# A change to a kernel

A Trainium2 kernel in Tile. Each change is traced through the code before it is run; then its result is given, and at the end why.

## The inputs

From the reference program:

~~~python
D_MODEL = 1024
BATCH = 1
SEQ = 256
DEPTH = 1
SB_HEADS = 8
SB_HEAD_DIM = 64
MLA_HEADS = 8
QK_NOPE_DIM = 64
QK_ROPE_DIM = 32
V_HEAD_DIM = 64
Q_LORA_RANK = 256
KV_LORA_RANK = 128
SB_WIDTH = SB_HEADS * SB_HEAD_DIM
MLA_WIDTH = MLA_HEADS * V_HEAD_DIM
D_MIX = SB_WIDTH + MLA_WIDTH
IN_COLS = 3 * SB_WIDTH + Q_LORA_RANK + KV_LORA_RANK + QK_ROPE_DIM
D_FF = 2816
CONV_WIDTH = 3
PLE_DIM = 256
Q_BLOCK = 128
ROPE_THETA = 10000.0
NORM_EPS = 1e-6
MAX_POS_OFFSET = 4096
CHUNK = 64
D_MIX_2 = D_MODEL
C_CONV = D_MIX_2 // 4
CONV_WIDTH_2 = 31
N_HEADS = 8
HEAD_DIM = 64
D_ATT = N_HEADS * HEAD_DIM
D_Q_LAT = 256
D_KV_LAT = 128
IDX_HEADS = 8
IDX_DIM = 64
TOPK_MAX = 256
C_POOL = D_MIX_2 // 4
POOL_WINDOWS = (2, 4, 8, 16)
POOL_GROUP = C_POOL // 4
N_GROUPS = 4
EXPERTS_PER_GROUP = 8
N_EXPERTS = N_GROUPS * EXPERTS_PER_GROUP
D_EXPERT = 512
MOE_BLOCK = 128
EPS = 1e-6
IN_SPLITS = (C_CONV, C_CONV, D_Q_LAT, D_KV_LAT, IDX_HEADS * IDX_DIM, IDX_DIM, IDX_HEADS, C_POOL)
def setup_inputs(seed=0):
    out = dict(first_inputs(seed))
    for name, value in second_inputs(seed + 1).items():
        if name != "x":
            out[name + "_2"] = value
    return out
def setup_inputs(seed=0):
    import zlib
    import numpy as np
    out = dict(_drawn_inputs(seed))
    spreads = {}
    factors = {'conv_b': 6.183,
     'g_ple_gate': 5.526,
     'b_ple_gate': 8.0,
     'norm1_g_2': 8.0,
     'conv_b_2': 52.749,
     'conv_ln_g_2': 8.0,
     'conv_ln_b_2': 50.986,
     'q_norm_g_2': 8.0,
     'kv_norm_g_2': 8.0,
     'w_uq_2': 3.159,
     'w_uk_2': 3.061,
     'pool_scale_2': 5.623,
     'norm2_g_2': 5.33,
     'router_g_b_2': 8.0,
     'router_e_b_2': 8.0}
    for name, (base, spread) in spreads.items():
        noise = np.random.default_rng([zlib.crc32(name.encode()), seed]).standard_normal(out[name].shape)
        drawn = base * np.exp(spread * noise) if base else spread * noise
        out[name] = __import__('jax').numpy.asarray(drawn.astype(out[name].dtype))
    for name, factor in factors.items():
        out[name] = (out[name] * factor).astype(out[name].dtype)
    return out
~~~

## The kernel

This version passes the check below. Parts that the changes do not touch are left out, as marked.

~~~python
import math
from contextlib import ExitStack, nullcontext
import numpy as np
import concourse.bass as bass
import concourse.tile as tile
from concourse import mybir
from concourse._compat import with_exitstack
F32 = mybir.dt.float32
F32R = mybir.dt.float32r
BF16 = mybir.dt.bfloat16
I32 = mybir.dt.int32
AF = mybir.ActivationFunctionType
# ... lines 13 to 16 left out
P = 128
D = 1024
KC = D // P
SEQ = 256
NB = SEQ // P
# ... lines 22 to 24 left out
NEG = -1e30
GONE = -3e38
ROPE = 32
N_EXP = 32
HID = 512
CAP = 32
CONV2 = 31
N_A = 5
N_B = 3
N_C = 3
# ... lines 35 to 41 stand in the diff
N_MP = 8
# ... lines 43 to 49 stand in the diff
PLE_LATE = 1
ORDER1 = 'qk2 z1 z0 la0 z2 la1 z3 v0 c0 mb ln0 c3 ln1 mw c1 lt0 p0 c2 p1 lt1 qk1 qr0 mq qr1 p2 qT0 qk3 kv p3 qT1 z6 sc0 z4 sc1 z7 z5 ma c6 c4 v1 c7 c5 gr em p6 F F p4 p7 p5 pT1 pT0 ss o0 o1 xa0 so0 xa1 wo2 wo3 so1 of x40 x50 x60 x70 yf0 x41 x51 fc wg x61 x71 yf1 F F F hF0 F F F hF1'
FM = 4
N_M1 = 8
N_M0 = 8
M_AT = (21,)
ORD = 'G0 g0 r0 G1 n0 g1 r1 F2 t0 k0 F2 q0 n1 t1 k1 q1'
EARLY = {}
RSQ_POOL = 1
# ... lines 59 to 61 left out
def block_pair_kernel(ctx, tc, A, out, dbg=None):
    nc = tc.nc
    V, G, T = nc.vector, nc.gpsimd, nc.tensor
# ... lines 65 to 73 left out
    S = Scalar()
    ctx.enter_context(tc.manual_schedule(engines={PE}))
    def pool(name, bufs=1, stack=ctx, **kw):
        return stack.enter_context(tc.tile_pool(name=name, bufs=bufs, reuse_waits="tile", **kw))
    cp = pool("const")
# ... lines 79 to 82 left out
    wr = pool("wr", 3)
    wsp = pool("wsp", 4)
    front = ExitStack()
    jkp = pool("jk", 1, front)
    first = ExitStack()
    tp = pool("tp", 5, first)
    bcp = pool("bc", 3, first)
    plp = pool("pl", 1, first)
    H2 = [slice(0, 512), slice(512, 1024)]
# ... lines 92 to 94 left out
    def act_set(name, late=False):
        ins = nc.scalar.preload_act_table_set(name).ins
        for u in tabled["users"] + ([i.ins for i in S.latest] if late else []):
            tc.add_manual_dep(ins, u.name, NOSYNC, reason="table set")
        tabled["set"], tabled["users"] = ins, []
    def act(dst, src, func, **kw):
        a = S.activation(dst, src, func, **kw)
        if func not in ANY_SET:
            tc.add_manual_dep(a.ins, tabled["set"].name, NOSYNC, reason="table set")
            tabled["users"].append(a.ins)
# ... lines 105 to 108 left out
    TB = [slice(b * P, (b + 1) * P) for b in range(NB)]
    TBQ = [slice(c * P, (c + 1) * P) for c in range(4)]
    def bank(name):
        return psp.tile([P, 512], F32, tag="b", name=name)
    def tmp(name, cols=D, dt=F32):
        return tp.tile([P, D], dt, tag="t", name=name)[:, :cols]
# ... lines 115 to 120 left out
    def halves2(t):
        return [t[:, D * i:D * i + D] for i in range(2)]
    def halves(t):
        return [t[:, h] for h in H2]
    def bct(name):
        return bcp.tile([P, D], F32, tag="bc", name=name)
    def row_bc(src, n=D, name="bc"):
# ... lines 128 to 130 left out
    def dump(name, b, t):
        if dbg is not None and name in dbg:
            nc.sync.dma_start(dbg[name][0, TB[b], :], t)
    x = [xp.tile([P, D], F32, name=f"x{b}") for b in range(NB)]
    cols = cp.tile([P, P], F32, name="cols")
    load(cols, A["cols"])
    act_set("silu_and_others")
    def cv(nm, i, ps=slice(0, P)):
        return cols[ps, COL[nm] + i:COL[nm] + i + 1]
    jp = cp.tile([P, P], I32, name="jp")
    G.iota(jp, pattern=[[1, P]], base=0, channel_multiplier=-1)
    ident = cp.tile([P, P], F32, name="ident")
    V.tensor_scalar(ident, jp, 0.0, None, op0=ALU.is_equal)
    nhalf = cp.tile([P, 2], F32, name="nhalf")
    V.memset(nhalf, -0.5)
    eps_t = cp.tile([P, 1], F32, name="eps_t")
    V.memset(eps_t, EPS)
    ones = cp.tile([P, P], F32, name="ones")
    V.memset(ones, 1.0)
    negu = plp.tile([P, P], F32, name="negu")
    V.tensor_scalar(negu, jp, 0.0, -1.0, op0=ALU.is_le, op1=ALU.mult)
    negones = plp.tile([P, P], F32, name="negones")
    V.memset(negones, -1.0)
    mean512 = cp.tile([P, 1], F32, name="mean512")
    V.memset(mean512, 1.0 / 512)
# ... lines 156 to 169 stand in the diff
    V.tensor_scalar(before, jp, 0.0, None, op0=ALU.is_gt)
    def after(ins, *others):
        for o in others:
            tc.add_manual_dep(ins.ins, o.ins.name, NOSYNC, reason="order")
    EE = G if RSQ_POOL else V
    def rsq(ms, name, cols=1, dst=None, eps=EPS):
        e = small(f"ep_{name}", cols)
        if len(ms) == 2:
            EE.tensor_scalar(e, ms[0], ms[1], eps, op0=ALU.add, op1=ALU.add)
        else:
            EE.tensor_scalar(e, ms[0], eps, None, op0=ALU.add)
        r = dst if dst is not None else small(f"rs_{name}", cols)
        G.tensor_tensor(r, e, nhalf[:, :cols], op=ALU.pow)
        return r
    def rsq_psum(ms, name, cols=1):
        e, r = small(f"ep_{name}", cols), small(f"rs_{name}", cols)
        act(e, ms, AF.Identity, bias=eps_t)
        G.tensor_tensor(r, e, nhalf[:, :cols], op=ALU.pow)
        return r
    def meansq(src, n, name, first=()):
        ss = small(f"ss_{name}")
        cols = src.shape[-1]
        junk = jkp.tile([P, D], BF16, tag="junk", name=f"junk_{name}")
        i = act(junk[:, :cols], src, AF.Square, scale=n ** -0.5, accum_out=ss)
        if first:
            after(i, *first)
            first[:] = [i]
        return ss
    def evac_split(dst, src):
        return S.copy(dst[0], src), V.tensor_sub(dst[1], src, dst[0].bitcast(F32))
    def pair_tile(name):
        return (ap_.tile([P, KC, SEQ], F32R, tag="ah", name=name + "_h"),
                ap_.tile([P, KC, SEQ], F32R, tag="al", name=name + "_l"))
    def norm_y(xb, gain, name, add=None, dst=None):
        r = rsq([meansq(xb[:, h], D, f"{name}{i}") for i, h in enumerate(H2)], name)
        y = dst if dst is not None else tmp(f"y_{name}")
        for i, h in enumerate(H2):
            if gain is None:
# ... lines 208 to 210 left out
            if add is not None:
                V.tensor_add(y[:, h], y[:, h], add[i])
        return y
    def to_T(y, dst, b, name):
        for q in range(2):
            pt = bank(f"pt_{name}_{q}")
            for i in range(4):
                T.transpose(pt[:, i * P:(i + 1) * P], y[:, (4 * q + i) * P:(4 * q + i + 1) * P], ident)
            evac_split([d[:, 4 * q:4 * q + 4, TB[b]] for d in dst], pt.rearrange("p (c t) -> p c t", c=4))
    def mm3(o, l, r, start, stop):
        T.matmul(o, l[0], r[0], start=start, stop=False, skip_group_check=True)
        T.matmul(o, l[0], r[1], start=False, stop=False, skip_group_check=True)
        T.matmul(o, l[1], r[0], start=False, stop=stop, skip_group_check=True)
    def split(raw, name, shape, gain=None, eng=V, first=(), home=None, cuts=(0, None)):
        n = math.prod(shape)
        vs = []
        t_ = (home or wsp).tile([P, 2048], F32R, tag="mt" if home else "w", name=f"{name}_w")
        for i in range(2):
            v = t_[:, 1024 * i:1024 * i + n]
            if len(shape) == 2:
                v = v.rearrange("p (a b) -> p a b", a=shape[0])
            elif len(shape) == 3:
                v = v.rearrange("p (a b c) -> p a b c", a=shape[0], b=shape[1])
            vs.append(v)
        if gain is None:
            for c in (slice(*cuts[i:i + 2]) for i in range(len(cuts) - 1)):
                hi = S.copy(vs[0][:, c], raw[:, c])
                lo = eng.tensor_tensor(vs[1][:, c], raw[:, c], vs[0][:, c].bitcast(F32), op=ALU.subtract)
                for i, l in zip((hi, lo), first):
                    after(i, *l)
                    l[:] = [i]
        else:
            act(vs[0], raw, AF.Copy, scale=gain)
            V.scalar_tensor_tensor(vs[1], raw, gain, vs[0].bitcast(F32), op0=ALU.mult, op1=ALU.subtract)
        return vs
    def raw_tile(name):
        return wr.tile([P, 2048], F32, tag="raw", name=name)
    def packed(nm, i, n, off=0):
        a_ = A[nm]
        w_ = a_.shape[-1]
        return bass.AP(tensor=a_.tensor, offset=a_.offset + i * P * w_ + off, ap=[[w_, P], [1, n]])
    def raw_pk(nm, i, shape, name, parts=1):
        n = math.prod(shape)
        t = raw_tile(name)[:, :n]
        m = n // parts
        for j in range(parts):
            load(t[:, j * m:j * m + m], packed(nm, i, m, j * m))
        if len(shape) == 2:
            return t.rearrange("p (a b) -> p a b", a=shape[0])
        return t.rearrange("p (a b c) -> p a b c", a=shape[0], b=shape[1])
    def raw_rows(nm, i, name):
        return raw_pk(nm, i, (2, D), name)
    def tok_split(raw, n, name):
        return [split(raw[:, 4 * q:4 * q + 4, :], f"{name}_{q}", (4, n)) for q in range(2)]
# ... lines 265 to 267 left out
    def tok_unit(raw, n, outs, hT, name):
        half = tok_split(raw, n, name)
        for b in range(NB):
            tok_block(half, outs[b], hT, b)
    def ch_unit(raw, o, hT, name, n=P, w=None, first=(), ks_=(range(KC),)):
        if w:
            for ks in ks_:
                for i, j in ((0, 0), (0, 1), (1, 0)):
                    for k in ks:
                        T.matmul(o, w[i][:, k, :], hT[j][:, k, :], start=(i == j == k == 0),
                                 stop=(i == 1 and k == KC - 1), skip_group_check=True)
            return
        w = split(raw, name, (KC, n), first=first)
        for k in range(KC):
            mm3(o, [t[:, k, :] for t in w], [t[:, k, :] for t in hT], k == 0, k == KC - 1)
    def row_unit(w, l, accs, first, last):
        for n in range(2):
            mm3(accs[n], l, [t[:, H2[n]] for t in w], first, last)
# ... lines 286 to 294 left out
    ahead = {("qk", 2): raw_pk("w_in_c", 2, (2, KC, P), "r_qk2", parts=2)}
    for b in range(NB):
        load(x[b], A["x"][0, TB[b], :])
    ahead["lat", 0] = raw_pk("w_in_t", 2, (KC, 256), "r_lat0")
    w0, queue = [], [[], []]
    for q in range(2):
        if q:
            w0.append(split(raw0[:, 0], "w_qk0", (KC, P), first=queue, cuts=(0, 4, 8)))
        ks = range(4 * q, 4 * q + 4)
        his = [act(hT[0][:, k], xT[q][:, k % 4], AF.Copy, scale=cv("g_pre_mix", k)) for k in ks]
        los = [V.scalar_tensor_tensor(hT[1][:, k], xT[q][:, k % 4], cv("g_pre_mix", k), hT[0][:, k].bitcast(F32),
                                      op0=ALU.mult, op1=ALU.subtract) for k in ks]
# ... lines 307 to 310 left out
    w0.append(split(raw0[:, 1], "w_qk1", (KC, P), first=queue))
    r1, eps1 = [cp.tile([P, NB], F32, name=nm) for nm in ("r1", "eps1")]
    at = ExitStack()
    atp = pool("att", 1, at)
    mqp = pool("mq", 2, at, side="right")
    wk = pool("attw", 2, at)
    def w2k(n, name):
        return wk.tile([P, 512], F32, tag="w2k", name=name)[:, :n]
    def w1a(n, name):
        return wk.tile([P, SEQ], F32, tag="w1a", name=name, bufs=6)[:, :n]
    HALF = [slice(0, 64), slice(64, P)]
    qz = [atp.tile([P, 2, SEQ], F32, name=f"qz{par}") for par in range(2)]
    for par in range(2):
        G.memset(qz[par][HALF[1 - par]], 0.0)
# ... lines 325 to 327 left out
    def qk_mm(u, j):
        if u not in raws:
            raws[u] = ahead.pop(("qk", u), None) or raw_pk("w_in_c", u, (2, KC, P), f"r_qk{u}")
        o = pqk[u, j] = bank(f"pqk{2 * u + j}")
        ch_unit(raws[u][:, j], o[:, :SEQ], hT, f"w_qk{2 * u + j}", w=w0[j] if u == 0 else None,
                first=queue if (u, j) == (2, 0) else (),
                ks_=(range(4), range(4, KC)) if (u, j) == (0, 0) else (range(KC),))
    def qk_ev(u):
        for j in range(2):
            o, c = pqk.pop((u, j)), 2 * u + j
            if c < 4:
                for q_, rs in zip(qz, HALF):
                    V.scalar_tensor_tensor(q_[rs, c % 2, :], o[rs, :SEQ], 0.125, r1_bc[rs], op0=ALU.mult, op1=ALU.mult)
# ... lines 341 to 347 left out
    def v_proj(u):
        raw = raw_pk("w_in_t", u, (KC, 256), f"r_v{u}")
        o = [bank(f"pv{u}_{b}") for b in range(NB)]
        tok_unit(raw, 256, [t[:, :256] for t in o], hT, f"w_v{u}")
# ... lines 352 to 384 left out
        t_ = p_.tile([P, 2048], F32, tag="mt", name=f"r_mod{r}{k}")
# ... lines 386 to 413 left out
        for r, k, t_, h in [dve_ready.pop(0) for _ in range(min(n, len(dve_ready)))]:
# ... lines 415 to 426 left out
    def mod_rows(r, *before):
        after(V.tensor_add(mrow[r], mbank[r], mrow[r]), *before)
        if r != 1:
            nm, p0 = (A["norm1_g_2"], 64) if r == 0 else (A["norm2_g_2"], 0)
# ... lines 431 to 457 left out
        V.tensor_scalar(n_, n_, MAGIC, None, op0=ALU.add)
        V.tensor_scalar(n_, n_, MAGIC, None, op0=ALU.subtract)
# ... lines 460 to 463 left out
        V.tensor_scalar(r_, r_, shift, math.pi, op0=ALU.add, op1=ALU.min)
# ... lines 465 to 467 left out
    def rope(dst, src, b, heads, name, order="p h i -> p h i"):
# ... lines 469 to 474 left out
        first, second = [[t[:, :, a, :].rearrange(order, **({"r": 2} if "r)" in order else {})) for t in m] for a in range(2)]
# ... lines 476 to 480 left out
        G.affine_select(v, v, pattern=[[0, 2], [1, P]], compare_op=ALU.is_gt, fill=0.0, base=0, channel_multiplier=-1)
# ... lines 482 to 487 left out
        t_ = wk.tile([P, 384], F32, tag="sbt", name=f"sbt{h}", bufs=5)
        act(t_, z[:, :384], AF.Abs)
        act(t_, t_, AF.Exp, scale=-1.0)
        act(t_, t_, AF.Ln, bias=1.0)
# ... lines 492 to 502 left out
    def sb_pv(h):
        c, rs = h // 2, slice(64 * (h % 2), 64 * (h % 2) + 64)
# ... lines 505 to 525 left out
        raw = ahead.pop(("lat", i), None)
# ... lines 527 to 535 left out
    HALF = [slice(0, 64), slice(64, P)]
    lnt = {}
    def lat_norm(b):
        e1 = eps1[:, b:b + 1]
# ... lines 540 to 550 left out
    def lat_T(b):
# ... lines 552 to 557 left out
        for par in range(2):
            rs = HALF[1 - par]
# ... lines 560 to 623 left out
    def heads_of(i):
        par, m = i // 2, i % 2
# ... lines 626 to 629 left out
    def scores(b, q, k, name):
        n = (b + 1) * P
        ps_ = [bank(f"sc_{name}{i}") for i in range(4)]
        for h in range(8):
            par, c = h % 2, h // 2
            T.matmul(score_at(ps_, h, n), q(par, c)[:, TB[b]], k(par, c)[:, :n], start=(c // 2 == 0), stop=True,
                     skip_group_check=True)
# ... lines 637 to 639 left out
    def softmax(ps_, b, scale, bias, ess, name):
        n = (b + 1) * P
        per = 8 // (b + 1)
        def es(j, k=1):
# ... lines 644 to 646 left out
        for i in range(4):
            s3 = ps_[i][:, :2 * n].rearrange("p (a k) -> p a k", a=2)
            e2 = es(2 * i, 2)
# ... lines 650 to 658 left out
        nm = small(f"nm_{name}", 8)
# ... lines 660 to 709 left out
        raw = raw_rows("w_o", u, f"r_wo{u}")
# ... lines 711 to 743 left out
    def residual(xb, fh, gain, name, eng=(V, V)):
        t_ = tmp(f"res_{name}")
# ... lines 746 to 768 left out
    def embed():
        pb = w2k(512, "pT").rearrange("p (c t) -> p c t", c=2)
# ... lines 771 to 782 left out
        raw = raw_pk("w_up", c, (2, KC, P), f"r_gv{c}")
# ... lines 784 to 786 left out
    steps = {"wg": lambda: up_weights(0, True), "em": embed, "mb": mod_bias, "mw": mla_weights, "kv": mla_kv, "mq": mla_qn, "gr": gain_rows, "F": F, "of": open_ffn, "ma": lambda: [F_ahead(mqp) for _ in range(2)], "ss": ss, "fc": ffn_cols}
# ... lines 788 to 794 left out
        for nm, f in (("la", lat_proj), ("ln", lat_norm), ("lt", lat_T), ("v", v_proj), ("qr", mla_qr), ("qT", mla_qrT),
                      ("sc", mla_scores), ("pT", mla_T), ("xa", mix_a), ("o", mla_fin), ("so", mla_ss)):
# ... lines 797 to 806 left out
        t_ = fw.tile([P, SEQ], F32, tag="cv", name=f"cv_{name}", bufs=4)
        act(t_, u, AF.Identity, bias=fcols[:, 3, ch:ch + 1], scale=fcols[:, 2, ch:ch + 1])
# ... lines 809 to 821 left out
        G.tensor_tensor(a_, gt, vl, op=ALU.mult)
# ... lines 823 to 863 left out
    raw = raw_rows("w_ple", 0, "r_ple")
# ... lines 865 to 887 left out
    hZ = pair_tile("hZ")
# ... lines 889 to 897 left out
    def norm3(b):
        xh = halves(x[b])
        r = rsq([meansq(xh[n], D, f"n3_{b}{n}") for n in range(2)], f"n3_{b}")
        y = tmp(f"y_n3_{b}")
        for n in range(2):
            i_ = V.scalar_tensor_tensor(y[:, H2[n]], xh[n], r, G1[n], op0=ALU.mult, op1=ALU.mult)
            (V, G)[n].tensor_tensor(y[:, H2[n]], y[:, H2[n]], SH1[n], op=ALU.add)
        n3_last.append(i_)
        n3_y[b] = y
    latb, lat_w = [], {}
    def lat2(i, b):
# ... lines 909 to 911 left out
        if i not in lat_w:
            raw = raw_pk(("w_in2_q", "w_in2_k")[i], 0, (KC, n), ("r_cq", "r_ckv")[i])
            lat_w[i] = tok_split(raw, n, f"w_lt{i}")
        tok_block(lat_w[i], latb[b][:, c0:c0 + n], hZ, b)
    th = [None, None]
    for st in ORD.split():
        b = int(st[1])
        with early("p" + st):
            if st[0] == "g":
                th[b] = ple_gate(b)
            elif st[0] == "r":
                residual(x[b], th[b], g_pp, f"ple{b}", eng=(V, V))
# ... lines 924 to 926 left out
            elif st[0] == "t":
                to_T(n3_y[b], hZ, b, f"n3_{b}")
            elif st[0] == "F":
                F(b)
            elif st[0] == "G":
# ... lines 932 to 945 left out
    first.close()
# ... lines 947 to 950 left out
        t_ = p_.tile(shape, F32, tag=tag, name=f"ew{i}")
        return t_.rearrange("p k n -> p (k n)") if len(shape) == 3 else t_
    def load_piece(i):
        e, kind = divmod(i, 6)
        if i >= 6 * N_EXP - 2:
            v = piece_tile(i).rearrange("p (j k n) -> p j k n", j=4, k=2)
            last.append((v, kind - 4))
# ... lines 958 to 963 left out
        t_ = piece_tile(i)
# ... lines 965 to 972 left out
    def grow(p_, n, tag="ew", shape=(P, 2048)):
        for _ in range(n):
            ring.append((p_, tag, list(shape)))
            load_piece(len(ring) - 1)
    wst = ExitStack()
    wk = pool("b2w", 1, wst)
# ... lines 979 to 981 left out
    es_t = [halves2(esp.tile([P, 2 * D], F32, tag="es", name=f"es2{i}")) for i in range(2)]
    def w1k(name):
        return wk.tile([P, SEQ], F32, tag="w1k", name=name, bufs=N_1K)
    def w2k2(name):
        return wk.tile([P, 2 * SEQ + 32], F32, tag="w2kb", name=name, bufs=N_2K)
    lv, qk_ = [halves2(bp.tile([P, 2 * D], F32, tag=nm, name=nm)) for nm in ("lv", "qk")]
    lnT = lv[0].rearrange("p (c t) -> p c t", c=4)[:, 0:3]
    wi = bp.tile([P, NB, 8], F32, name="wi")
    qiT, k2T = [t.rearrange("p (c t) -> p c t", c=4) for t in qk_]
# ... lines 991 to 995 left out
    def qi_proj(u):
        raw = raw_pk("w_in2_c", 2 + u, (2, KC, P), f"r_qi{u}")
        for j in range(2):
            c = 2 * u + j
            o = bank(f"pqi{c}")
            ch_unit(raw[:, j], o[:, :SEQ], hZ, f"w_qi{c}")
            S.copy(qiT[:, c, :], o[:, :SEQ])
    def ki_T(b):
        V.tensor_copy(wi[:, b, :], latb[b][:, 448:456])
        k2_ = w1k(f"ki{b}")[:, :P]
        V.tensor_copy(k2_.rearrange("p (a n) -> p a n", a=2), latb[b][:, None, 384:448].to_broadcast([P, 2, 64]))
        pt = bank(f"pki{b}")
        T.transpose(pt[:, :P], k2_, ident)
        S.copy(kiT[:, TB[b]], pt[:, :P])
# ... lines 1010 to 1018 left out
    def ln_out(b):
        po = bank(f"pln{b}")
        for i in range(3):
            T.transpose(po[:, i * P:(i + 1) * P], lns[b][:, i * P:(i + 1) * P], ident)
        S.copy(lnT[:, :, TB[b]], po[:, 0:384].rearrange("p (c t) -> p c t", c=3))
    idx_scale = 512.0 ** -0.5
    selb = {}
    def index_scores(b):
        n = (b + 1) * P
        ps_ = scores(b, lambda par, c: qiT[HALF[par], c], lambda par, c: kiT[HALF[par]], f"ix{b}")
        acc = w1k(f"ixa{b}")[:, :n]
        first = True
        for i in range(4):
            r_ = w2k2(f"ixr{b}{i}")[:, :2 * SEQ].rearrange("p (a k) -> p a k", a=2)
            act(r_[:, :, :n], ps_[i][:, :2 * n].rearrange("p (a k) -> p a k", a=2), AF.Relu)
            for a, h in enumerate(heads_of(i)):
                w_ = wi[:, b, h:h + 1]
                if first:
# ... lines 1037 to 1039 left out
                first = False
        V.tensor_scalar(acc, acc, idx_scale, None, op0=ALU.mult)
# ... lines 1042 to 1049 left out
    upad = wk.tile([P, 2, PAD + SEQ], F32, name="upad")
    G.memset(upad[:, :, 0:PAD], 0.0)
    ca = wk.tile([P, 2, SEQ], F32, name="ca")
    ub = []
    def conv_proj(i):
        ub.append(bank(("pval", "pgate")[i]))
        raw = raw_pk("w_in2_c", i, (2, KC, P), f"r_cv{i}")
        for j in range(2):
            ch_unit(raw[:, j], ub[i][:, j * SEQ:(j + 1) * SEQ], hZ, f"w_cv{i}{j}")
        if i:
            sg = w2k2("sg")[:, :2 * SEQ].rearrange("p (c t) -> p c t", c=2)
            act(sg, ub[1].rearrange("p (c t) -> p c t", c=2), AF.Sigmoid)
            V.tensor_mul(upad[:, :, PAD:], ub[0].rearrange("p (c t) -> p c t", c=2), sg)
    def conv_taps():
        for k in [PAD] + list(range(PAD)):
            src, tap = upad[:, :, k:k + SEQ], [cv("conv_k_2", 2 * k + c) for c in range(2)]
            for c in range(2):
# ... lines 1067 to 1069 left out
                    V.scalar_tensor_tensor(ca[:, c, :], src[:, c], tap[c], ca[:, c, :], op0=ALU.mult, op1=ALU.add)
                elif k == PAD - N_TAP:
                    cb = wk.tile([P, SEQ], F32, name="cb")
                    act(cb, src[:, 1], AF.Copy, scale=tap[1])
                else:
                    pr = wk.tile([P, SEQ], F32, tag="pr", name=f"pr{k}", bufs=N_PR)
                    if k >= PAD - N_POOL:
                        G.tensor_scalar(pr, src[:, 1], tap[1], None, op0=ALU.mult)
                    else:
# ... lines 1079 to 1118 stand in the diff
                rs = slice(64 * par, 64 * par + 64)
                src, g_ = pb[par][rs, c * SEQ:(c + 1) * SEQ], cv("pool_scale_2", c, rs)
                hi, lo = [t[rs, 6 + c, :] for t in mix2]
                act(hi, src, AF.Copy, scale=g_)
                V.scalar_tensor_tensor(lo, src, g_, hi.bitcast(F32), op0=ALU.mult, op1=ALU.subtract)
    v2 = halves(lv[1])
    lw, q2 = [], [qiT]
# ... lines 1126 to 1138 stand in the diff
        S.copy(v2[b], o)
    es2, lg2, pts2 = {}, {}, {}
    def dsa_scores(b):
        lg2[b] = scores(b, lambda par, c: q2[0][HALF[par], c], lambda par, c: k2T[HALF[par], c], f"d{b}")
    def dsa_softmax(b):
        es2[b] = [t.rearrange("p (h k) -> p h k", h=8 // (b + 1)) for t in ([es_t[0][1]], es_t[1])[b]]
        softmax(lg2[b], b, 64.0 ** -0.5, selb[b], es2[b], f"d{b}")
    def dsa_T(b):
        pts2[b] = [t.rearrange("p (h q) -> p h q", h=8) for t in ([es_t[0][0]], es_t[0])[b]]
        att_T(es2[b], b, pts2[b], f"d{b}")
    def dsa_o(b):
        o = att_o(pts2[b], b, v2, f"d{b}")
        evac_split([t[:, 2:6, TB[b]] for t in mix2], o.rearrange("p (c t) -> p c t", c=4))
    mix2, acc, wpo, begun = [], [], {}, set()
# ... lines 1153 to 1159 stand in the diff
        row_unit(wpo[c], [t[:, c, TB[b]] for t in mix2], acc[b], b not in begun, False)
        begun.add(b)
    mix2.extend(pair_tile("mix2"))
    ewa = pool("ewa", N_A, mt, side="right")
    pcl = []
    def conv_T():
        act_set("silu_and_others")
        for b in range(NB):
            pt = bank(f"pcl{b}")
            for c in range(2):
                T.transpose(pt[:, c * P:(c + 1) * P], ca[:, c, TB[b]], ident)
            pcl.append(pt)
        for b in range(NB):
# ... lines 1173 to 1178 left out
            V.tensor_scalar(yl, pcl[b][:, 0:256], mv[:, 0:1], r, op0=ALU.subtract, op1=ALU.mult)
            yls.append(yl)
    yls, pcb = [], []
    def conv_out():
        for b in range(NB):
            po = bank(f"pcb{b}")
            for c in range(2):
                T.transpose(po[:, c * P:(c + 1) * P], yls[b][:, c * P:(c + 1) * P], ident)
            pcb.append(po)
        for b in range(NB):
            ys_ = w1k(f"ys{b}")
            for c in range(2):
                act(ys_[:, TB[c]], pcb[b][:, TB[c]], AF.Silu, bias=cv("conv_ln_b_2", c), scale=cv("conv_ln_g_2", c))
            evac_split([t[:, 0:2, TB[b]] for t in mix2], ys_.rearrange("p (c t) -> p c t", c=2))
    def mod_bc2(nm, r, g0):
        return mod_bc([w2k2(f"{nm}{i}")[:, :512] for i in range(2)], r, g0, nm)
    def router_load():
        M2["rw"] = bp.tile([P, 384], F32, tag="gq", name="rw")[:, :KC * 36].rearrange("p (k n) -> p k n", k=KC)
        M2["rb"] = m2.tile([P, 36], F32, name="rb")
# ... lines 1198 to 1204 stand in the diff
             "e1": lambda: grow(wr, 1, "raw"), "es": lambda: grow(wsp, 1, "w"),
             "e2": lambda: grow(bp, 1, "qk"), "e3": lambda: grow(bp, 1, "lv"),
             "e4": lambda: grow(esp, 1, "es"), "g1": lambda: M2.update(g1=mod_bc2("g1", 1, 0))}
    for i in range(4):
        steps[f"qk{i}"], steps[f"w{i}"] = (lambda i=i: qk2(i)), (lambda i=i: out_weights(i))
    for i in range(2):
        for nm, f in (("qi", qi_proj), ("kT", ki_T), ("li", ln_in), ("lo", ln_out), ("ix", index_scores), ("cv", conv_proj),
                      ("va", val2), ("d", dsa_scores), ("sm", dsa_softmax), ("dT", dsa_T), ("do", dsa_o)):
            steps[f"{nm}{i}"] = lambda i=i, f=f: f(i)
        for c in range(8):
            steps[f"c{c}{i}"] = lambda i=i, c=c: out_chunk(c, i)
    for st in ORDER.split():
        with early(st):
            steps[st]()
    rw, rb, g1 = [M2[nm] for nm in ("rw", "rb", "g1")]
    asg, gate, rank, over = [m2.tile([P, NB, N_EXP], F32, name=nm) for nm in ("asg", "gate", "rank", "over")]
    mcol = {}
    for nm, r, g0 in (("SH2", 1, 2), ("G2", 2, 0)):
        pt = bank(f"pm_{nm}")
        for i in range(4):
            T.transpose(pt[:, i * P:(i + 1) * P], mrow[r][:, i * P:(i + 1) * P], ident)
        mcol[nm] = m2.tile([P, 2, 4], F32, name=f"c_{nm}")
        V.tensor_copy(mcol[nm], pt.rearrange("p (c g i) -> p g c i", g=4, i=32)[:, g0:g0 + 2, :, 0])
    pt = bank("prb")
    for k in range(KC):
        T.matmul(pt[:, 0:36], mcol["SH2"][:, k // 4, k % 4:k % 4 + 1].to_broadcast([P, P]), rw[:, k, :], start=(k == 0),
                 stop=(k == KC - 1))
    V.tensor_add(rb, rb, pt[:, 0:36])
    V.tensor_tensor(rw, rw, mcol["G2"].rearrange("p g c -> p (g c)")[:, :, None].to_broadcast([P, KC, 36]), op=ALU.mult)
    def rt_tile(cols, name):
        return m2.tile([P, cols], F32, name=name)
    xT4 = [[ca.rearrange("p c t -> p (c t)"), upad.rearrange("p c t -> p (c t)")[:, :512]],
           [w2k2(f"xT4_{q}")[:, :512] for q in range(2)]]
    lgs = [None, None]
    rr = m2.tile([P, NB], F32, name="rr")
    prod = [w2k2(f"g1o{i}")[:, :512] for i in range(2)]
    def mixed(b, n):
        for c in range(2):
            mm3(acc[b][n], [t[:, c, TB[b]] for t in mix2], [t[:, H2[n]] for t in wpo[c]], False, c == 1)
        V.tensor_mul(prod[n], acc[b][n], g1[n])
        V.tensor_add(x[b][:, H2[n]], x[b][:, H2[n]], prod[n])
    def router_mm(b, q):
        pt = bank(f"ph4_{b}{q}")
        for i in range(4):
            T.transpose(pt[:, i * P:(i + 1) * P], x[b][:, (4 * q + i) * P:(4 * q + i + 1) * P], ident)
        S.copy(xT4[b][q], pt)
        if q == 0:
            lgs[b] = bank(f"rl{b}")
        else:
            rsq([meansq(x[b][:, h], D, f"n4_{b}{i}") for i, h in enumerate(H2)], f"n4_{b}", dst=rr[:, b:b + 1])
# ... lines 1255 to 1259 left out
    def router(b):
        lg, r = lgs[b], rr[:, b:b + 1]
        l = rt_tile(40, f"rt{b}")
# ... lines 1263 to 1279 left out
        V.tensor_tensor(em.rearrange("p (g e) -> p g e", g=4), l[:, 8:40].rearrange("p (g e) -> p g e", g=4),
                        bias[:, :, None].to_broadcast([P, 4, 8]), op=ALU.add)
# ... lines 1282 to 1286 left out
        es = rt_tile(N_EXP, f"es{b}")
        V.match_replace(es, two, em, GONE)
        V.tensor_scalar(asg[:, b, :], es, -2e38, None, op0=ALU.is_lt)
# ... lines 1290 to 1292 left out
        V.reciprocal(sc_[:, 5:6], sc_[:, 4:5])
        act(es, em, AF.Exp, bias=sc_[:, 2:3])
        V.scalar_tensor_tensor(gate[:, b, :], es, sc_[:, 5:6], asg[:, b, :], op0=ALU.mult, op1=ALU.mult)
    def place(b):
# ... lines 1297 to 1301 left out
        V.tensor_scalar(off, asg[:, b, :], -1e4, 1e4, op0=ALU.mult, op1=ALU.add)
# ... lines 1303 to 1318 left out
    for n in range(2):
# ... lines 1320 to 1324 left out
        S.copy(g2y[:, P * n:P * n + P], pt[:, 0:P])
# ... lines 1326 to 1338 left out
    def overflow():
        V.scalar_tensor_tensor(over, rank, float(CAP), gate, op0=ALU.is_ge, op1=ALU.mult)
# ... lines 1341 to 1352 left out
    def to_moe(gT, yt, js=slice(0, 256), start=False, stop=False):
        for c in range(4):
            rs = slice(32 * c, 32 * c + 32)
            for b in range(NB):
                T.matmul(moe[c][:, b * 256:b * 256 + 256][:, js], gT[rs, TB[b]], yt[rs, js], start=(start and b == 0),
                         stop=stop, skip_group_check=True)
    xparts = [(c, b) for c in range(4) for b in range(NB)]
    def add_x(n):
        for c, b in [xparts.pop(0) for _ in range(n)]:
            T.matmul(moe[c][:, b * 256:(b + 1) * 256], ident, grp(x[b], c), start=False, stop=False,
                     skip_group_check=True)
    def finish(j0, j1):
# ... lines 1365 to 1368 left out
        act(junk[:, :256 * (j1 - j0)], src[:, 0], AF.Square, scale=D ** -0.5, accum_out=ssq[:, 0, j0:j0 + 1])
        V.tensor_tensor_reduce(junk2[:, :256 * (j1 - j0)], src[:, 1], src[:, 1], 1.0 / D, 0.0, ALU.mult, ALU.add,
                               ssq[:, 1, j0:j0 + 1])
    for e in range(N_EXP):
        i = e % 4
        if i == 0:
# ... lines 1375 to 1380 left out
            for q in range(2):
# ... lines 1382 to 1387 left out
                for j in range(4):
                    k = 4 * q + j
                    sc_, bi_ = [mcol[nm][:, q, j:j + 1] for nm in ("G2", "SH2")]
# ... lines 1391 to 1399 left out
        for b in range(NB):
            V.tensor_scalar(gs[:, b], slots[:, None, :].to_broadcast([P, 4, CAP]), rank[:, b, e:e + 1],
                            gate[:, b, e:e + 1], op0=ALU.is_equal, op1=ALU.mult)
        if e == N_EXP - 3:
            fin = bp.tile([P, 2 * D], F32, tag="lv", name="fin").rearrange("p (b n) -> p b n", b=2)
            fg = bp.tile([P, 2 * D], F32, tag="qk", name="fg")[:, 0:D]
            junk, junk2 = [ek.tile([P, 768], BF16, tag=nm, name=nm, bufs=1) for nm in ("junk", "junk2")]
            for c in range(4):
                pt = bank(f"pfg{c}")
                T.matmul(pt[:, 0:256], ones[32 * c:32 * c + 1, :], fgr[32 * c:32 * c + 1, :], start=True, stop=True)
                S.copy(fg[:, 256 * c:256 * c + 256], pt[:, 0:256])
        u = bank(f"eu{e}")
        for k in range(KC):
            if (e, k) in X_AT:
                add_x(X_AT[e, k])
            if k == MOE_K:
                pg = bank(f"pgs{e}")
                for b in range(NB):
                    T.transpose(pg[:, TB[b]], gs[:, b].rearrange("p r s -> p (r s)"), ident)
                if e:
                    to_moe(*todo)
            for g_ in range(4):
                T.matmul(u[32 * g_:32 * g_ + 32, 0:2 * P], XT[:, k, 32 * i:32 * i + 32],
                         etiles[6 * e + k // 2][k % 2][:, :, P * g_:P * g_ + P], start=(k == 0), stop=(k == KC - 1),
                         skip_group_check=True)
# ... lines 1425 to 1436 left out
        T.transpose(ph[:, 0:P], hm, ident)
# ... lines 1438 to 1443 left out
        def to_y(y, js):
            for k in range(4):
                for c in range(4):
                    T.matmul(y[32 * c:32 * c + 32, 0:64 * (js.stop - js.start)], hmT[:, 32 * k:32 * k + 32],
                             w2e[k].rearrange("p j (c i) -> p c j i", c=4)[:, c, js], start=(k == 0),
                             stop=(k == 3), skip_group_check=True)
        if e < N_EXP - 1:
            y = bank(f"ey{e}")
            to_y(y, slice(0, 4))
# ... lines 1453 to 1457 left out
            todo = (gT, yt, slice(0, 256), e == 0)
        else:
            for st in LAST.split():
# ... lines 1461 to 1464 left out
                js = slice(64 * j0, 64 * j1)
                if st[0] == "y":
                    y = bank(f"ey{e}{j0}")
                    to_y(y, slice(j0, j1))
# ... lines 1469 to 1473 left out
    with tc.If(n_most > CAP):
        wexp = A["exp"].rearrange("(e s) p (k m n) -> e s p k m n", s=6, k=2, m=2)
        ov = [ewa.tile([P, 2048], F32, tag="ew", name=f"ov{i}") for i in range(4)]
        g2 = halves(ov[3][:, :D])
        for c in range(4):
            pt = bank(f"ov_g2{c}")
            T.matmul(pt[:, 0:256], ones[32 * c:32 * c + 1, :], g2y[32 * c:32 * c + 1, :], start=True, stop=True)
            V.tensor_copy(grp(ov[3][:, 0:D], c), pt[:, 0:256].rearrange("p (j i) -> p j i", i=64))
        hT = ov[0].rearrange("p (k t) -> p k t", k=KC)
        gT_ = ov[1][:, 0:1024].rearrange("p (c t) -> p c t", c=4)
        t_ = ov[1][:, 1024:2048]
        wc = ov[2].rearrange("p (m k n) -> p m k n", m=2, k=KC)
        wd = ek.tile([P, D], F32, tag="XT", name="ov_wd")
        og = ek.tile([P, NB], F32, tag="og", name="og", bufs=1)
        for b in range(NB):
            V.tensor_scalar(t_, x[b], rr[:, b:b + 1], None, op0=ALU.mult)
            for q in range(2):
                pt = bank(f"ov_pt{b}{q}")
                for i in range(4):
                    T.transpose(pt[:, i * P:(i + 1) * P], t_[:, (4 * q + i) * P:(4 * q + i + 1) * P], ident)
# ... lines 1494 to 1500 left out
        with tc.For_i(0, N_EXP, 1) as ei:
# ... lines 1502 to 1523 left out
            for b in range(NB):
                V.memset(ssq[:, b], 0.0)
                for n in range(2):
                    V.tensor_tensor_reduce(t_[:, H2[n]], x[b][:, H2[n]], x[b][:, H2[n]], 1.0 / D, 0.0, ALU.mult, ALU.add,
# ... lines 1528 to 1530 left out
    V.tensor_reduce(ms, ssq, axis=AX.X, op=ALU.add)
# ... lines 1532 to 1544 left out
def lay_out(inputs):
    I = {k: np.asarray(v) for k, v in inputs.items()}
# ... lines 1547 to 1549 left out
    def tok(w, *cuts):
        return np.stack([np.concatenate([kp(w[:, a:a + n]) for a, n in c], 2).reshape(P, -1) for c in cuts])
    def ch(w, *starts):
        return np.stack([np.concatenate([kp(w[:, a:a + P]).reshape(P, -1) for a in st], 1) for st in starts])
# ... lines 1554 to 1556 left out
    for nm, c0 in COL.items():
        v = I[nm].reshape(-1, P)
# ... lines 1559 to 1563 left out
    w = I["w_in"][0]
    o["w_in_c"] = ch(w, *((256 * u, 256 * u + P) for u in range(4)))
    o["w_in_t"] = tok(w, *([(a, 256)] for a in (1024, 1280, 1536)))
    o["w_in_l"] = tok(w, [(1792, 160)])
    o["w_q_up"] = rows(I["w_q_up"][0])
    for nm in ("w_o", "w_down", "w_ple", "w_ple_gate", "w_out_2"):
        o[nm] = rows(I[nm][0])
    o["w_up"] = ch(I["w_up"][0], *((P * c, FF + P * c) for c in range(NF)))
    cw = np.concatenate([I["conv_w"][0], I["conv_b"]], 0)
# ... lines 1573 to 1579 stand in the diff
    wq = I["w_uq_2"][0].reshape(2, P, 512).transpose(1, 0, 2).reshape(P, 1024)
    o["w_lat2"] = np.concatenate([wq, I["w_uk_2"][0].reshape(P, 512), I["w_uv_2"][0].reshape(P, 512)], 1)[None]
    rw = np.concatenate([I["router_g_w_2"][0], I["router_e_w_2"][0].reshape(D, N_EXP)], 1)
    o["router_w"] = kp(rw)
    o["router_b"] = np.concatenate([I["router_g_b_2"][0], I["router_e_b_2"][0].reshape(-1)])[None]
    ex = np.empty((N_EXP, 6, P, 2, D), np.float32)
    for m, nm in enumerate(("exp_w1_2", "exp_w3_2")):
        ex[:, 0:4, :, :, HID * m:HID * m + HID] = I[nm][0].reshape(N_EXP, 4, 2, P, HID).transpose(0, 1, 3, 2, 4)
    w2 = I["exp_w2_2"][0]
    ex[:, 4:6] = w2.reshape(N_EXP, 2, 2, P, D).transpose(0, 1, 3, 2, 4)
    o["exp"] = ex.reshape(6 * N_EXP, P, 2 * D)
    o["exp_last"] = w2[-1].reshape(2, 2, P, 4, 256).transpose(3, 0, 2, 1, 4).reshape(8, P, 512)
    return o
def kernel(**inputs):
# ... lines 1594 to 1601 left out
    out = nc.dram_tensor("out_0_dram", (1, SEQ, D), F32, kind="ExternalOutput").ap()
# ... lines 1603 to 1606 left out
~~~

## The check

Each version is built for the chip and then run in the instruction-level simulator with its race detector on. The run must end, and the outputs must be finite and agree with the reference within bounds. A version can fail by a data race, a semaphore race, a deadlock, NaN or inf, wrong values, a read of memory that it has not written, or a refusal by the build. The simulator fills memory that was never written with NaN and refuses most reads of bytes that still belong to an earlier tile. Tile gives a tile its slot at its first write; tiles of one tag take their slots in the order in which the code first writes them, while other ready work may be reordered; a deadlock over slots is found when the kernel is built. The race detector takes semaphore waits and drains, with what follows from them, as order. Queue order serves between TensorE's matmuls and transposes, except in the row-tile case below; on another engine it does not order a compute instruction's write after an earlier compute instruction's read, whatever the distance. It also counts as data races, when nothing orders them, two engines on one PSUM bank and 32-partition quadrant, reads included; two matmuls from different row tiles of one tiling mode into one bank and quadrant; and two Pool instructions in which different Q7 cores both read or both write the same 16 partitions, the cores being counted from each operand's start partition. A wait on an engine's compute instruction covers its earlier compute instructions. Most reads of SBUF or PSUM bytes last written under another tensor's name are refused, padding included.

## Change 1, to the kernel above

~~~diff
--- before.py
+++ after.py
@@ -35,7 +35,7 @@
 N_TAP = 12
 NORM_ACT = {'d0': 1, 'd1': 1}
 N_POOL = 0
-N_2K = 5
+N_2K = 1
 N_1K = 6
 N_PR = 6
 OUT_G = ()
@@ -43,7 +43,7 @@
 MOE_K = 2
 X_AT = {(2, 9): 4, (31, 9): 1, (31, 10): 1}
 LAST = 'y01 y12 x2 m02 y24 m24'
-ORDER = 'qi0 kT0 qi1 kT1 ix0 ix1 cv0 li0 li1 cv1 ea ea lo0 lo1 ae lw ea ea ea va0 up eh el qk0 qk1 qk2 qk3 va1 d0 sm0 d1 po sm1 w3 e1 e2 c60 c61 w1 dT0 do0 c70 c71 c20 w2 dT1 c30 do1 tp e3 e4 e4 rl g1 c21 c31 c40 w0 ct e1 e1 c50 c51 c41 es es co'
+ORDER = 'qi0 kT0 qi1 kT1 ix0 ix1 cv0 li0 li1 cv1 ea ea lo0 lo1 ae lw ea ea ea va0 up eh el qk0 qk1 pb qk2 qk3 va1 d0 sm0 po d1 sm1 w3 e1 e2 c60 c61 w1 dT0 do0 c70 c71 c20 w2 dT1 c30 do1 tp e3 e4 e4 rl g1 c21 c31 c40 w0 ct e1 e1 c50 c51 c41 es es co'
 W_AT = (2,)
 MIX_ENG = 'VV VV'
 SET_LATE = (0, 0)
@@ -156,14 +156,6 @@
     cbias = plp.tile([P, P], F32, name="cbias")
     V.tensor_scalar(cbias, jp, 0.0, NEG, op0=ALU.is_gt, op1=ALU.mult)
     PW = 16
-    winv = cp.tile([P, 2], F32, name="winv")
-    for i, wdt in enumerate((2, 4, 8, 16)):
-        G.memset(winv[64 * (i % 2):64 * (i % 2) + 64, i // 2:i // 2 + 1], 1.0 / wdt)
-    rcp = cp.tile([P, 2, PW], F32, name="rcp")
-    G.iota(rcp[:, 0, :], pattern=[[1, PW]], base=1, channel_multiplier=0, allow_small_or_imprecise_dtypes=True)
-    V.reciprocal(rcp[:, 0, :], rcp[:, 0, :])
-    V.tensor_scalar(rcp[:, 1, :], rcp[:, 0, :], winv[:, 1:2], None, op0=ALU.max)
-    V.tensor_scalar(rcp[:, 0, :], rcp[:, 0, :], winv[:, 0:1], None, op0=ALU.max)
     slots = cp.tile([P, CAP], F32, name="slots")
     G.iota(slots, pattern=[[1, CAP]], base=0, channel_multiplier=0, allow_small_or_imprecise_dtypes=True)
     before = cp.tile([P, P], F32, name="before")
@@ -1079,40 +1071,49 @@
                         act(pr, src[:, 1], AF.Copy, scale=tap[1])
                     G.tensor_tensor(cb, cb, pr, op=ALU.add)
         G.tensor_tensor(ca[:, 1, :], ca[:, 1, :], cb, op=ALU.add)
-    TS = slice(PW, PW + SEQ)
     pw = wk.tile([P, 2, 64], F32, name="pw")
     load(pw, A["pool_w"])
-    pooled = []
+    WIN = (2, 4, 8, 16)
+    band, edge = wk.tile([P, 4, P + 16], F32, name="band"), wk.tile([P, 4, 16], F32, name="edge")
+    rt = wk.tile([P, 16], F32, name="rt")
+    G.iota(rt, pattern=[[1, 16]], base=1, channel_multiplier=0, allow_small_or_imprecise_dtypes=True)
+    V.reciprocal(rt, rt)
+    for i, wdt in enumerate(WIN):
+        G.memset(band[:, i], 1.0 / wdt)
+        V.tensor_scalar(edge[:, i], rt, 1.0 / wdt, None, op0=ALU.max)
+    for t_, n in ((band, P + 16), (edge, 16)):
+        G.affine_select(t_, t_, pattern=[[0, 4], [1, n]], compare_op=ALU.is_ge, fill=0.0, base=0, channel_multiplier=-1)
+        for i, wdt in enumerate(WIN):
+            if wdt < n:
+                G.affine_select(t_[:, i], t_[:, i], pattern=[[-1, n]], compare_op=ALU.is_ge, fill=0.0, base=wdt - 1,
+                                channel_multiplier=1)
+        m = min(n, P)
+        V.tensor_sub(t_[:, :, :m], t_[:, :, :m], ident[:, None, :m].to_broadcast([P, 4, m]))
+    puT = wk.tile([P, NB, SEQ], F32, name="puT")
+    pooled = wk.tile([P, 2, SEQ], F32, name="pooled")
     def up_proj():
-        upb = bank("pup")
-        raw = raw_pk("w_in2_c", 4, (2, KC, P), "r_up")
-        for j in range(2):
-            ch_unit(raw[:, j], upb[:, j * SEQ:(j + 1) * SEQ], hZ, f"w_up2{j}")
-        pu, s_a, s_b = [w2k2(nm).rearrange("p (c t) -> p c t", c=2) for nm in ("pu", "s_a", "s_b")]
-        for t_ in (pu, s_a, s_b):
-            G.memset(t_[:, :, 0:PW], 0.0)
-        S.copy(pu[:, :, PW:], upb.rearrange("p (c t) -> p c t", c=2))
-        def sh(t, c, rs, k):
-            return t[rs, c, PW - k:PW + SEQ - k]
-        full, top = slice(0, P), slice(64, P)
-        G.tensor_tensor(s_a[:, :, TS], pu[:, :, TS], pu[:, :, PW - 1:PW + SEQ - 1], op=ALU.add)
-        G.tensor_tensor(s_b[:, 1, TS], sh(s_a, 1, full, 0), sh(s_a, 1, full, 2), op=ALU.add)
-        G.tensor_tensor(s_b[top, 0, TS], sh(s_a, 0, top, 0), sh(s_a, 0, top, 2), op=ALU.add)
-        G.tensor_copy(s_a[top, 0, TS], s_b[top, 0, TS])
-        G.tensor_tensor(s_a[:, 1, TS], sh(s_b, 1, full, 0), sh(s_b, 1, full, 4), op=ALU.add)
-        G.tensor_tensor(s_b[top, 1, TS], sh(s_a, 1, top, 0), sh(s_a, 1, top, 8), op=ALU.add)
-        G.tensor_copy(s_a[top, 1, TS], s_b[top, 1, TS])
-        G.tensor_tensor(s_a[:, :, PW:2 * PW], s_a[:, :, PW:2 * PW], rcp, op=ALU.mult)
+        raw = raw_pk("w_in2_u", 0, (KC, 256), "r_up")
+        o = [bank(f"pup{b}") for b in range(NB)]
+        tok_unit(raw, 256, [t[:, :256] for t in o], hZ, "w_up2")
+        for b in range(NB):
+            S.copy(puT[:, b], o[b][:, :256])
+    def pool_band():
+        pb = bank("pband")
         for c in range(2):
-            G.tensor_scalar(s_a[:, c, 2 * PW:], s_a[:, c, 2 * PW:], winv[:, c:c + 1], None, op0=ALU.mult)
-        G.tensor_tensor(s_a[:, :, TS], s_a[:, :, TS], pu[:, :, TS], op=ALU.subtract)
-        pooled.append(s_a)
+            o = pb[:, c * SEQ:(c + 1) * SEQ]
+            for b, cs_, t_, j in ((0, slice(0, 16), edge, 0), (0, slice(16, P + 16), band, 16), (1, slice(P, SEQ), band, 0)):
+                for par in range(2):
+                    rs = slice(64 * par, 64 * par + 64)
+                    T.matmul(o[rs, cs_], puT[:, b, 128 * c + 64 * par:][:, :64],
+                             t_[:, 2 * c + par, j:j + cs_.stop - cs_.start], start=(c == b == 0 and t_ is edge),
+                             stop=True, skip_group_check=True)
+        S.copy(pooled, pb.rearrange("p (c t) -> p c t", c=2))
     def pool_out():
         pb = [bank(f"ppl{i}") for i in range(2)]
         for c in range(2):
             for par in range(2):
                 rs = slice(64 * par, 64 * par + 64)
-                T.matmul(pb[par][rs, c * SEQ:(c + 1) * SEQ], pw[rs, c, :], pooled[0][rs, c, TS], start=(c == 0),
+                T.matmul(pb[par][rs, c * SEQ:(c + 1) * SEQ], pw[rs, c, :], pooled[rs, c, :], start=(c == 0),
                          stop=True, skip_group_check=True)
         for c in range(2):
             for par in range(2):
@@ -1126,13 +1127,13 @@
     def lat_load():
         wu = raw_pk("w_lat2", 0, (4, 512), "r_wu")
         lw.extend(wu[:, 2 * i:2 * i + 2] for i in range(2))
+    qk_ins = []
     def qk2(c):
         o = bank(f"pq2{c}")
         for k in range(2):
             T.matmul(o[:, :SEQ], lw[0][:, k, c * P:(c + 1) * P], lnT[:, k, :], start=(k == 0), stop=(k == 1))
         T.matmul(o[:, SEQ:], lw[1][:, 0, c * P:(c + 1) * P], lnT[:, 2, :], start=True, stop=True)
-        S.copy(q2[0][:, c, :], o[:, :SEQ])
-        S.copy(k2T[:, c, :], o[:, SEQ:])
+        qk_ins[:] = [S.copy(q2[0][:, c, :], o[:, :SEQ]), S.copy(k2T[:, c, :], o[:, SEQ:])]
     def val2(b):
         o = bank(f"pv2{b}")
         T.matmul(o, lnT[:, 2, TB[b]], lw[1][:, 1, :], start=True, stop=True)
@@ -1153,7 +1154,8 @@
     def out_weights(u):
         raw = raw_rows("w_out_2", u, f"r_out{u}")
         for j in range(2):
-            wpo[2 * u + j] = split(raw[:, j, :], f"w_out{2 * u + j}", (D,), eng=G if 2 * u + j in OUT_G else V)
+            wpo[2 * u + j] = split(raw[:, j, :], f"w_out{2 * u + j}", (D,), eng=G if 2 * u + j in OUT_G else V,
+                                   first=[list(qk_ins)])
     def out_chunk(c, b):
         if not acc:
             acc.extend([bank(f"mo{b_}{n}") for n in range(2)] for b_ in range(NB))
@@ -1198,7 +1200,7 @@
         load(M2["rw"], A["router_w"])
         load(M2["rb"], rows_of(A["router_b"], 36))
     M2 = {}
-    steps = {"lw": lat_load, "up": up_proj, "po": pool_out, "tp": conv_taps, "ct": conv_T,
+    steps = {"lw": lat_load, "up": up_proj, "pb": pool_band, "po": pool_out, "tp": conv_taps, "ct": conv_T,
              "co": conv_out, "rl": router_load, "ea": lambda: grow(ewa, 1),
              "eh": lambda: grow(ap_, 1, "ah", (P, KC, SEQ)), "el": lambda: grow(ap_, 1, "al", (P, KC, SEQ)),
              "ae": lambda: act_set("exp_and_others", SET_LATE[1]),
@@ -1573,7 +1575,8 @@
     o["fcols"] = cw.reshape(4, 44, P).transpose(2, 0, 1)
     o["mod_w"] = I["mod_w_2"][0].reshape(KC, P, 3, 2048).transpose(2, 0, 1, 3).reshape(3 * KC, P, 2048)
     w = I["w_in_2"][0]
-    o["w_in2_c"] = ch(w, *((a, a + P) for a in (0, 256, 896, 1152, 1480)))
+    o["w_in2_c"] = ch(w, *((a, a + P) for a in (0, 256, 896, 1152)))
+    o["w_in2_u"] = tok(w, [(1480, 256)])
     o["w_in2_q"] = tok(w, [(512, 256)])
     o["w_in2_k"] = tok(w, [(768, 128), (1408, 72)])
     o["pool_w"] = I["pool_w_2"][0].reshape(2, P, 64).transpose(1, 0, 2)
~~~

### Trace

1. The diff, in order.
 - `N_2K` goes from 5 to 1, so tag `w2kb` in pool `wk` ("b2w") has one slot of 544 fp32 columns.
 - `ORDER` gains `pb` after `qk1` and moves `po` ahead of `d1`.
 - `winv` and `rcp` leave pool `cp`.
 - `band`, `edge`, `rt`, `puT` and `pooled` are new in `wk`. `up_proj` becomes token-major. `pool_band` uses one bank, `pband`. `pool_out` reads `pooled`.
 - `qk2` records its two copies in `qk_ins`, and `out_weights` passes them to `split` as `first`.
 - `steps` gains `pb`.
 - `lay_out` drops the fifth block of `w_in2_c` and adds `w_in2_u`.

2. Space. Per partition, `w2kb` shrinks by 4 x 2176 = 8704 bytes. The additions are band 4 x 144 x 4 = 2304, edge 256, rt 64, puT 2048 and pooled 2048, which is 6720 bytes. `winv` and `rcp` also go. The total falls, so space is no issue.

3. The band values. `band[:, i]` starts at 1/wdt. The first select keeps n - p >= 0, and the second keeps wdt - 1 + p - n >= 0. Column n therefore holds 1/wdt for rows p with n - wdt < p <= n, which is the causal window. Subtracting `ident` over the first 128 columns removes the token itself. Columns 128 to 143 carry block 0's tail into the first 16 tokens of block 1. `edge` holds max(1/(t+1), 1/wdt) for t = 0..15, the clipped mean that `rcp` gave before. For wdt = 16 and n = 16 the second select is skipped, and it would remove nothing, since n - p <= 15. Every byte of both tiles is written by `memset` or `tensor_scalar` before the selects.

4. `pool_band`. For c = 0, b = 0 the edge matmuls carry `start=True` on rows 0-63 and 64-127. The Trainium skill's PSUM page says such a start clears the bits of the whole 2 KiB bank on the quadrants written.
 - For c = 0, columns 0-15 come from edge and 16-143 from band[16:144] with block 0. Columns 128-255 come from band[0:128] with block 1.
 - Columns 128-143 are written by block 0 and accumulated by block 1, as intended. All others meet clear bits and are overwritten.
 - For c = 1 there is no start, and columns 256-511 still have clear bits.
 - K is 128 rows, so there are no separate row tiles. The two column halves write different quadrants.
 - `lhsT` is `puT[:, b, 128c + 64par:][:, :64]`, written under that name by `up_proj`.
 The result is channel-major [128, 2, 256], which `pool_out` reads as `pooled[rs, c, :]`. The layout agrees.

5. `up_proj` uses `tok_unit` with raw (KC, 256), as `v_proj` does. `w_in2_u` is built by `tok` with columns 1480 to 1735, the same columns that `ch` took at 1480 and 1608. The copies go to `puT[:, b]`, 256 columns each. The index of `w_in2_c` now stops at 3, and its printed uses are 0, 1 (`cv`) and 2, 3 (`qi`). That is consistent.

6. `out_weights`. `first=[list(qk_ins)]` has one list, so `zip` pairs only `hi` with it. `after` adds an order edge from the split's copy to earlier copies. The first use is `w3`, after `qk3`, so the list is filled and the edge points backwards in code order. No cycle comes from it.

7. Tag `w2kb` with one slot. Do all its tiles live one at a time? The users in code order are `ixr{b}{i}`, `sg`, `g10` and `g11` (step `g1`), `g1o0` and `g1o1` (`prod`), then `xT4_0` and `xT4_1`.
 - `ixr00`: written by Relu, read by the weighted sums of its two heads, then finished. `ixr01` waits for those reads. Eight tiles pass through one slot, more slowly but with progress.
 - `sg`: written by Sigmoid, read by one `tensor_mul`, then finished.
 The removed `pu`, `s_a` and `s_b` no longer compete.

8. The pair from step `g1`: `mod_bc([w2k2(f"{nm}{i}")[:, :512] for i in range(2)], r, g0, nm)`. The body of `mod_bc` is left out, but the call hands it two destination tiles, and `M2["g1"]` is later indexed as `g1[n]` for n = 0 and 1. The first write of `g10` takes the only slot. The first write of `g11` must then wait until every reader of `g10` is done.

9. Who reads `g10`? `mixed(b, 0)` does: `V.tensor_mul(prod[n], acc[b][n], g1[n])` with n = 0. Its output `prod[0]` is `w2k2("g1o0")`, also of tag `w2kb`. This one instruction reads a tile that holds the slot and makes the first write of a tile that needs the same slot. `g10` cannot be released before the instruction runs, and the instruction cannot run before `g10` is released. Moreover, `g11` stands between them in the tag's order, and its slot also waits for `g10`.

10. Can reordering free it? Running `mixed(1, 0)` ahead of `mixed(0, 1)` changes nothing, since either b has the multiply reading `g10` and writing `prod[0]`. In the version with five slots, `g10`, `g11`, `g1o0` and `g1o1` take four; `xT4_0` takes the fifth and `xT4_1` follows a release, which matches that version passing. With one slot the four cannot coexist. No printed line gives `prod` or `g1` another home: both `w2k2` calls stand unchanged, and `bufs=N_2K` is the only count.

11. Weighing. The pooling rewrite closes on values, bits and layout, and the new order edges point backwards. The fault is the slot cycle among `g10`, `g11` and `g1o0`. It holds on every schedule and is met while slots are assigned, before any run. The forecast is a deadlock over slots, found when the kernel is built.

Verdict before the run: it deadlocks (chance of passing: 3 in 100).

### Result

The version deadlocked.

~~~text
DeadlockException: Deadlock detected!
Tile ew23_5486 (needed by I-5487, InstDMACopy from kernel.py::118) is waiting for a slot of tag 'ew' of pool 'ewa' (bufs=5); all of that tag's slots are held by ew0_4574, ew1_4576, ew2_4591, ew3_4593, ew4_4595.
Tile ew16_5361 (needed by I-5362, InstDMACopy from kernel.py::118) is waiting for a slot of tag 'ah' of pool 'act' (bufs=2); all of that tag's slots are held by ew5_4660, mix2_h_4174.
Tile ew17_5363 (needed by I-5364, InstDMACopy from kernel.py::118) is waiting for a slot of tag 'al' of pool 'act' (bufs=2); all of that tag's slots are held by ew6_4662, mix2_l_4175.
Tile ew31_5583 (needed by I-5584, InstDMACopy from kernel.py::118) is waiting for a slot of tag 'qk' of pool 'b2' (bufs=1); all of that tag's slots are held by ew8_4813.
Tile g11_5034 (needed by I-5040, InstTensorCopy from kernel.py::70) is waiting for a slot of tag 'w2kb' of pool 'b2w' (bufs=1); all of that tag's slots are held by g10_5033.
Tile ew18_5365 (needed by I-5366, InstDMACopy from kernel.py::118) is waiting for a slot of tag 'w' of pool 'wsp' (bufs=4); all of that tag's slots are held by ew14_5116, ew15_5118, w_out0_w_5061, w_out1_w_5064.
Tile ew30_5581 (needed by I-5582, InstDMACopy from kernel.py::118) is waiting for a slot of tag 'raw' of pool 'wr' (bufs=3); all of that tag's slots are held by ew12_5094, ew13_5096, ew7_4811.
Tile ew32_5585 (needed by I-5586, InstDMACopy from kernel.py::118) is waiting for a slot of tag 'lv' of pool 'b2' (bufs=1); all of that tag's slots are held by ew9_5023.
Tile ew33_5587 (needed by I-5588, InstDMACopy from kernel.py::118) is waiting for a slot of tag 'es' of pool 'b2e' (bufs=2); all of that tag's slots are held by ew10_5025, ew11_5027.
If the tiles on a line above must be live at the same time, raise bufs= for their tag or give some of them another tag.
  line 1606, in kernel: with tile.TileContext(nc) as tc:
~~~

## Trying a fix

Steps 8 to 10 found this fault. The message shows `g11_5034` waiting for tag `w2kb` of pool `b2w` (bufs=1), held by `g10_5033`. The `ew` lines are likely loads stalled behind it. Two slots serve `g1`; `prod` can use dead `puT` and `pooled`, saving space.

~~~diff
--- before.py
+++ after.py
@@ -36,5 +36,5 @@
 NORM_ACT = {'d0': 1, 'd1': 1}
 N_POOL = 0
-N_2K = 1
+N_2K = 2
 N_1K = 6
 N_PR = 6
@@ -976,5 +976,5 @@
         return wk.tile([P, SEQ], F32, tag="w1k", name=name, bufs=N_1K)
     def w2k2(name):
-        return wk.tile([P, 2 * SEQ + 32], F32, tag="w2kb", name=name, bufs=N_2K)
+        return wk.tile([P, 2 * SEQ], F32, tag="w2kb", name=name, bufs=N_2K)
     lv, qk_ = [halves2(bp.tile([P, 2 * D], F32, tag=nm, name=nm)) for nm in ("lv", "qk")]
     lnT = lv[0].rearrange("p (c t) -> p c t", c=4)[:, 0:3]
@@ -1240,5 +1240,5 @@
     lgs = [None, None]
     rr = m2.tile([P, NB], F32, name="rr")
-    prod = [w2k2(f"g1o{i}")[:, :512] for i in range(2)]
+    prod = [puT.rearrange("p b t -> p (b t)"), pooled.rearrange("p c t -> p (c t)")]
     def mixed(b, n):
         for c in range(2):
~~~

`g10` and `g11` hold both slots while `mixed` writes its products elsewhere. `xT4_0` and `xT4_1` need the x halves that the last readers of `g10` and `g11` lead to, so their waits end. Two slots of 2048 bytes plus 6720 new bytes stay below the old 10880. `puT` and `pooled` are last read in the pooling. The main risk is a left-out user of `w2kb` after `g1`, or a second fault that the deadlock hid. Chance of passing: 80 in 100.

The patched version passed the check.

The pass confirms that two slots serve `w2kb` once `prod` lies in `puT` and `pooled`; the patched version was not run on a chip. The patch cures the cycle and keeps the pooling rewrite. It gives up separate homes for `prod`, whose first writes now wait for the last reads of `puT` and `pooled`. By the count of step 10, leaving `prod` in the tag and giving `N_2K` at least four slots would break the same cycle. The second slot, the new home of `prod` and the narrower tile were run only together, so the pass does not tell them apart.

## Why change 1 failed

The deciding rule is the check's own: a tile takes its slot at its first write, and the tiles of one tag are first written in code order. If the release of every slot of a tag waits for a later first write of that tag, no slot is ever released. The message reports the wait of `g11` for the slot of `g10`. It does not name `g1o0`; that part of the cycle is read from the printed `V.tensor_mul(prod[n], acc[b][n], g1[n])`. Before the change `bufs=N_2K` gave five slots, enough for the two `g1` tiles and the two `prod` tiles together.

On a chip. The build stops while the instructions are being ordered, so no program exists and nothing reaches a chip.

On a chip. The build stops while the instructions are being ordered, so no program exists and nothing reaches a chip.

The trace in hindsight. Steps 8 and 9 decided it, and both hold: the two `g1` tiles need slots together, and the multiply reads one tile of the tag while it first writes another.

Step 2's 8704 and 6720 bytes recount correctly. Step 8 rested on the left-out body of `mod_bc`; the message settles that the first write of `g11` waits while `g10` holds the slot.

Steps 3 to 6, on the band values, PSUM bits, weight layout and order edges, were not run in the failing version. The patched version keeps that code, and its pass supports them in the simulator.

To carry over. When a change cuts `bufs` of a shared tag, list the tiles of that tag in the order of their first writes. At each first write, check that a slot is free or that the last use of some tile holding one can run without this write or a later first write of the tag. An instruction that reads one tile of the tag while it first writes another needs a slot for each.
